# A change to a kernel

A Trainium2 kernel in raw Bass. Each change is traced through the code before it is run; then its result is given, and at the end why.

## The inputs

From the reference program:

~~~python
D_MODEL = 1024
BATCH = 1
SEQ = 512
DEPTH = 2
N_EVEN = (DEPTH + 1) // 2
N_ODD = DEPTH // 2
DN_ALPHA = (2 * DEPTH) ** 0.25
DN_BETA = (8 * DEPTH) ** -0.25
LN_EPS = 1e-5
RWKV_WIDTH = D_MODEL // 2
RWKV_HEAD_DIM = 64
RWKV_HEADS = RWKV_WIDTH // RWKV_HEAD_DIM
W_LORA = 64
A_LORA = 64
G_LORA = 128
RWKV_GN_EPS = 64e-5
RWKV_COLS = 3 * RWKV_WIDTH + W_LORA + A_LORA + G_LORA
RWKV_SPLITS = [RWKV_WIDTH, 2 * RWKV_WIDTH, 3 * RWKV_WIDTH, 3 * RWKV_WIDTH + W_LORA, 3 * RWKV_WIDTH + W_LORA + A_LORA]
LRU_WIDTH = D_MODEL // 2
LRU_BLOCKS = 8
LRU_BLOCK = LRU_WIDTH // LRU_BLOCKS
LRU_C = 8.0
LRU_CONV = 4
EVEN_IN = RWKV_COLS + 2 * LRU_WIDTH
EVEN_MIX = RWKV_WIDTH + LRU_WIDTH
CONF_WIDTH = D_MODEL // 2
CONF_CONV = 31
SSM_INNER = D_MODEL
SSM_HEAD_DIM = 64
SSM_HEADS = SSM_INNER // SSM_HEAD_DIM
SSM_GROUPS = 2
SSM_HEADS_PER_GROUP = SSM_HEADS // SSM_GROUPS
SSM_STATE = 128
SSM_CONV = 4
SSM_CHUNK = 128
SSM_XBC = SSM_INNER + 2 * SSM_GROUPS * SSM_STATE
N_MEM = 256
~~~

The reference program's inputs, by name, type and shape:

~~~text
x: float32 [1, 512, 1024]
mem: float32 [1, 256, 1024]
ev_w_in: float32 [1, 1024, 2816]
ev_mu: float32 [1, 1792]
ev_w0: float32 [1, 512]
ev_w2: float32 [1, 64, 512]
ev_a0: float32 [1, 512]
ev_a2: float32 [1, 64, 512]
ev_g2: float32 [1, 128, 512]
ev_k_k: float32 [1, 512]
ev_k_a: float32 [1, 512]
ev_r_k: float32 [1, 8, 64]
ev_gn_g: float32 [1, 512]
ev_gn_b: float32 [1, 512]
ev_lru_conv_w: float32 [1, 4, 512]
ev_lru_conv_b: float32 [1, 512]
ev_lru_wa: float32 [1, 8, 64, 64]
ev_lru_ba: float32 [1, 512]
ev_lru_wx: float32 [1, 8, 64, 64]
ev_lru_bx: float32 [1, 512]
ev_lru_lam: float32 [1, 512]
ev_w_out: float32 [1, 1024, 1024]
od_w_in: float32 [1, 1024, 3600]
od_cf_conv_w: float32 [1, 31, 512]
od_cf_conv_b: float32 [1, 512]
od_cf_ln_g: float32 [1, 512]
od_cf_ln_b: float32 [1, 512]
od_ssm_conv_w: float32 [1, 4, 1536]
od_ssm_conv_b: float32 [1, 1536]
od_dt_bias: float32 [1, 16]
od_a_log: float32 [1, 16]
od_d_skip: float32 [1, 16]
od_ssm_norm_g: float32 [1, 1024]
od_w_out: float32 [1, 1536, 1024]
xa_wq: float32 [2, 1024, 1024]
xa_wk: float32 [2, 1024, 1024]
xa_wv: float32 [2, 1024, 1024]
xa_wo: float32 [2, 1024, 1024]
ffn_w1: float32 [2, 1024, 4096]
ffn_w2: float32 [2, 4096, 1024]
ln_mix_g: float32 [2, 1024]
ln_mix_b: float32 [2, 1024]
ln_mem_g: float32 [2, 1024]
ln_mem_b: float32 [2, 1024]
ln_ffn_g: float32 [2, 1024]
ln_ffn_b: float32 [2, 1024]
~~~

## The kernel

This version passes the check below. Parts that the changes do not touch are left out, as marked.

~~~python
from collections import deque
from contextlib import ExitStack
import concourse.bass as bass
from concourse import mybir
F32 = mybir.dt.float32
F32R = mybir.dt.float32r
ALU = mybir.AluOpType
ACT = mybir.ActivationFunctionType
AX_X = mybir.AxisListType.X
P = 128
T = 512
D = 1024
KD = D // P
NT = T // P
MEM = 256
HALF = 512
CHUNK = 1024
W_SLOTS = 3
PAD = 4
PW = PAD + T
ALPHA = 4.0 ** 0.25
# ... lines 22 to 25 left out
QUARTERS = 4
# ... lines 27 to 29 left out
SC = 128
NSC = T // SC
CONF_TAPS = 31
POOL_TAPS = 14
DVE_TAPS = CONF_TAPS - POOL_TAPS - 1
CP = 32
# ... lines 36 to 39 left out
PLACE1 = [(("cgate", "cval")[_i % 2], _i // 2) for _i in range(8)] + [("dtin", 0)] + [("xbc", _i) for _i in range(12)] + \
# ... lines 41 to 48 left out
FIRST = {}
_n = 0
for _name, _count in STREAM:
    FIRST[_name] = _n
# ... lines 53 to 58 stand in the diff
             ("ccw", CONF_TAPS * 4), ("ccb", 4), ("clg", 4), ("clb", 4),
             ("scw", 48), ("scb", 12), ("sng", 8), ("dsk", 8), ("lng", 48), ("lnb", 48), ("dtb", 1), ("alog", 1)]
VEC = {}
_n = 0
for _name, _count in VEC_TILES:
# ... lines 64 to 66 left out
TILES = []
for _l in range(2):
    if _l == 0:
# ... lines 70 to 75 left out
        TILES += [("rgt0", 2), ("rtw0", 2), ("rgt1", 2), ("rtw1", 2), ("rg", 4), ("rat0", 2), ("rrho0", 2), ("rat1", 2),
                  ("rrho1", 2)]
        TILES += [("rst", 4), ("ro", 4)]
# ... lines 79 to 95 stand in the diff
    for _q in range(QUARTERS):
        TILES += [(f"up{_l}_{_q}", 8), (f"down{_l}_{_q}", 8)]
    if _l == 0:
        TILES += [("lnt0_2", 8)]
BANK = {}
AFTER = {}
TILE_OWNER = []
_made = {}
_free = deque(range(8))
_last = [None] * 8
for _name, _count in TILES:
    if _name == "free cacc":
        _free.append(BANK["cacc", _count])
        continue
    for _i in range(_made.get(_name, 0), _made.get(_name, 0) + _count):
        _b = _free.popleft()
        BANK[_name, _i] = _b
        AFTER[_name, _i] = _last[_b]
        _last[_b] = (_name, _i + 1)
        TILE_OWNER.append((_name, _i + 1))
        if _name != "cacc":
            _free.append(_b)
    _made[_name] = _made.get(_name, 0) + _count
TILES = [_tile for _tile in TILES if _tile[0] != "free cacc"]
FAMILY, BEFORE = {}, {}
_seen = {}
for _name, _count in TILES:
    _kind = _name.rstrip("0123456789_")
    FAMILY[_name] = _kind
    BEFORE.setdefault(_name, _seen.get(_kind, 0))
    _seen[_kind] = _seen.get(_kind, 0) + _count
GROUP = {"rdec": "rlora", "ra": "rlora", "rg": "rlora", "rgt": "rt", "rtw": "rt", "rat": "rt", "rrho": "rt",
         "cmean": "c", "csum": "c", "crb": "c"}
for _name in "rss rbon rprod rtok rw lru ryt rz rback stok slast sxt sbt scb sst yoff sbc sy rsum rbc".split():
    GROUP[_name] = _name
RELEASED = {("rst", 1): 3, ("rst", 2): 4, ("rst", 3): 7, ("rst", 4): 7,
            ("ro", 1): 3, ("ro", 2): 4, ("ro", 3): 7, ("ro", 4): 8}
MADE = {_kind: [] for _kind in GROUP.values()}
_n = 0
for _name, _i in TILE_OWNER:
# ... lines 136 to 138 left out
def build(nc, x_tok, x_feat, mem_feat, weights, vectors, lora, lru_w, ln_rows, out):
    with ExitStack() as ctx:
        base = (nc.sbuf_base + 31) // 32 * 32
        place = {"at": base}
        def sb(name, shape, dt=F32, at=None):
            size = 4
            for n in shape[1:]:
                size *= n
            if at is None:
                at = place["at"]
                place["at"] = at + (size + 31) // 32 * 32
            return nc.alloc_sbuf_tensor_at(name, shape, dt, offset=at)
# ... lines 151 to 156 left out
        act_hi = sb("act_hi", [P, 12, T], F32R)
        act_lo = sb("act_lo", [P, 12, T], F32R)
        aux_at = place["at"]
# ... lines 160 to 170 left out
        ident = sb("ident", [P, P])
        ones = sb("ones", [P, P])
# ... lines 173 to 182 left out
        identr = sb("identr", [P, P], F32R, at=eye2_at)
        causal = sb("causal", [P, NSC, SC], at=eye2_at + P * 4)
        causalr = sb("causalr", [P, T], F32R, at=eye2_at + P * 4)
        m_scan = sb("m_scan", [P, T])
        small = sb("small", [P, 256])
        lnst = sb("lnst", [P, NT, 12])
        lnmv = sb("lnmv", [P, NT, 2])
# ... lines 190 to 195 stand in the diff
        lru_at = place["at"]
        lru_sb = sb("lru_sb", [P, 8, P])
        p0 = sb("p0", [P, 22, PW], at=aux_at)
# ... lines 199 to 205 left out
        NBT = [pair("nbt0", h_at, 0), pair("nbt1", h_at, 1)]
# ... lines 207 to 220 left out
        SLOT0 = [2, 3, 0, 1, 4, 5, 6, 7]
# ... lines 222 to 239 left out
        p1 = sb("p1", [P, 29, PW], at=aux_at)
        after_p1 = (aux_at + 29 * PW * 4 + 31) // 32 * 32
        cu = sb("cu", [P, 4, CP + T], at=after_p1)
        cacc = sb("cacc", [P, 4, T], at=after_p1 + 4 * (CP + T) * 4)
        cacc2 = sb("cacc2", [P, 2, T], at=gb_at + 4096)
        sconv = sb("sconv", [P, 2, T], at=after_p1 + 4 * (CP + T) * 4 + 8192)
        cprod = sb("cprod", [P, 2, T], at=lru_at)
        sdt = sb("sdt", [16, 2, T], at=lora_at)
# ... lines 248 to 255 stand in the diff
        xdtd = sb("xdtd", [P, 2, HALF], at=h_at + 12288)
        bt = sb("bt", [P, NSC, 256], at=gb_at)
        cbt = sb("cbt", [P, 2, T], at=gb_at + 4096)
        csq = sb("csq", [P, 4, T], at=after_p1)
        mts = sb("mts", [P, 4, T], at=after_p1)
        spill = nc.dram_tensor("spill", [P, NT, D], F32).ap()
        stm = sb("stm", [P, 4, NSC, 16])
        def mt(n):
            return mts[:, n % 4]
        def xdt(c):
# ... lines 266 to 272 stand in the diff
        def S(name):
            if name not in sems:
                sems[name] = ctx.enter_context(nc.semaphore(name))
            return sems[name]
# ... lines 277 to 279 left out
        def bank(stg, i):
            return ps[BANK[stg, i]]
        def of(stg, suffix, n):
            return S(FAMILY[stg] + suffix), BEFORE[stg] + n
        def made(kind, n):
            return S("mixer_mm"), MADE[kind][n - 1]
# ... lines 286 to 294 left out
        def _(sp):
# ... lines 296 to 305 left out
            for c in range(2, N_CHUNKS):
                if c >= W_SLOTS:
                    sp.wait_ge(S("w_split"), c - W_SLOTS + 1)
                sp.dma_start(w_raw[:, c % W_SLOTS], weights[SOURCE[c]]).then_inc(landed[c % W_SLOTS], 16)
# ... lines 310 to 336 left out
        def _(pool):
# ... lines 338 to 353 left out
            pool.tensor_scalar(center[:], bdones[:], -1.0 / RD, None, ALU.mult).then_inc(S("pool_step"), 1)
            fill.n += 1
            pool.wait_ge(S("pool_step"), fill.n)
            pool.tensor_tensor(center[:], center[:], ident[:], ALU.add).then_inc(S("pool_step"), 1)
# ... lines 358 to 390 left out
            pool.memset(small[:, 250:251], GN_EPS).then_inc(S("masks"), 1)
# ... lines 392 to 411 left out
            pool.wait_ge(*made("rprod", 10))
            clear(yt_(0, 2), 0)
            pool.wait_ge(*made("rprod", 20))
            clear(yt_(1, 2), 0)
            for j in range(4):
                pool.wait_ge(S("lru_out"), 2 * j + 2)
                pool.tensor_tensor(lc[:, j], lc[:, j], li[:, j], ALU.mult).then_inc(S("l_gx"), 1)
                if j in (1, 2):
                    for b in range(2):
                        pool.wait_ge(*made("rz", 4 * j - 2 + 2 * b))
                        clear(yt_(b, j + 2), 0)
            for b in range(2):
                pool.wait_ge(*made("ryt", 9 + b))
# ... lines 425 to 429 left out
            fill(m_scan[:].rearrange("p (c t) -> p c t", t=SC)[:, :, 0:1], 0.0)
            fill(causal[:], 0.0)
            sel(causal[:], ALU.is_ge, 0, [[0, NSC], [1, SC]], -1, -1e30)
# ... lines 433 to 440 stand in the diff
                    pool.tensor_tensor(cacc2[:, j % 2], cacc2[:, j % 2], cprod[:, added % 2], ALU.add)\
                        .then_inc(S("c_add"), 1)
                    pool.wait_ge(S("c_add"), added)
            pool.wait_ge(S("h_out"), 16)
            pool.wait_ge(S("s_dtee"), 1)
            for n in range(6):
                c, q = divmod(n, 2)
                pool.wait_ge(S("sxt_out"), n + 1)
                if n >= 2:
                    pool.wait_ge(*made("sst", n - 1))
                cols = slice(q * 512, q * 512 + 512)
                pool.tensor_tensor(xdtd[:, q].rearrange("p (h v) -> p h v", v=64),
                                   xdt(c)[:, cols].rearrange("p (h v) -> p h v", v=64),
                                   bc(stm[:, 2, c, 8 * q:8 * q + 8], 64), ALU.mult).then_inc(S("s_xdtd"), 1)
        @block.tensor
        def _(pe):
            def take(stg, i):
                if AFTER[stg, i]:
                    pe.wait_ge(*out_sem(*AFTER[stg, i]))
                return bank(stg, i)
            def mm3(o, whi, wlo, xhi, xlo, first, last):
# ... lines 462 to 468 stand in the diff
                    s = c % W_SLOTS
                    if k == 0:
                        banks[i] = take(*place[i]) if place else take(stg, i)
                        pe.wait_ge(S("w_split"), c + 1)
                    cols = slice(k * P, k * P + P)
                    last = mm3(banks[i][:, 0:n], w_hi[:, s, cols], w_lo[:, s, cols], xhi[:, k, 0:n], xlo[:, k, 0:n],
                               k == 0, k == KD - 1)
                    if k == KD - 1:
                        last.then_inc(S("chunk_done"), 1)
                first = 0
                if ready:
                    for k in range(KD + 1):
                        if k < KD:
                            pe.wait_ge(*ready(k))
                            piece(0, k)
                        if k:
                            piece(1, k - 1)
                    first = 2
                for i in range(first, count):
                    if i in between:
# ... lines 489 to 494 stand in the diff
                    o = [take(stg, half * tiles + t) for t in range(tiles)]
                    c0 = FIRST[stg] + half * n_half
                    def product(k, t):
                        s, kk = (c0 + k // 2) % W_SLOTS, k % 2
                        cols = slice(kk * HALF, kk * HALF + HALF)
# ... lines 500 to 503 left out
                    for i in range(n_half - together):
                        pe.wait_ge(S("w_split"), c0 + i + 1)
                        for k in (2 * i, 2 * i + 1):
                            if between and half == 0 and k in between:
                                between[k]()
                            if ready and half == 0:
                                pe.wait_ge(*ready(k))
# ... lines 511 to 514 left out
                    for t in range(tiles):
                        for k in range(kts - 2 * together, kts):
                            if ready and half == 0 and t == 0:
                                pe.wait_ge(*ready(k))
# ... lines 519 to 530 left out
            def low_rank(b):
                if b:
                    pe.wait_ge(S("r_ops"), 1)
                else:
                    pe.wait_ge(S("r_lora"), 2)
                    pe.wait_ge(S("masks"), 1)
# ... lines 537 to 720 left out
            def even_back():
                pe.wait_ge(S("ro_out"), 2 * NT)
                for jj in range(4):
# ... lines 724 to 726 left out
                    last.then_inc(S("mixer_mm"), 1)
            def lru():
                pe.wait_ge(S("l_conv"), 4)
                for j in range(4):
                    for m in range(2):
                        o = take("lru", 2 * j + m)
                        pe.matmul(o[:], lru_sb[:, 4 * m + j], lc[:, j], start=True, stop=True)\
                            .then_inc(S("mixer_mm"), 1)
            def even_mixer():
                def project(n):
                    feature_major(IN0[n][0], IN0[n][1], act_hi, act_lo, T,
                                  ready=(lambda k: (S("x_split"), k // 2 + 1)) if n == 0 else None)
# ... lines 739 to 760 left out
                for b in range(2):
                    pe.wait_ge(*out_sem(f"rz{b}_5", 1))
                    transitions(b, 0)
                even_output()
                for b in range(2):
                    transitions(b, 1)
                scan()
# ... lines 768 to 794 stand in the diff
            def dt_tokens():
                pe.wait_ge(S("s_acum"), 1)
                for m in range(2):
# ... lines 798 to 800 left out
                    last.then_inc(S("mixer_mm"), 1)
            def dt_last():
                o = take("slast", 0)
                pe.wait_ge(*out_sem("stok", 2))
                pe.matmul(o[:, 0:64], lastrow[:], stm[:, 1].rearrange("p c h -> p (c h)"), start=True, stop=True)\
                    .then_inc(S("mixer_mm"), 1)
            def values_to_tokens(c):
                pe.wait_ge(S("s_conv"), 8)
                for q in range(2):
                    o = take("sxt", 2 * c + q)
                    for j in range(4):
                        last = pe.transpose(o[:, j * P:j * P + P],
                                            p1[:, XS + 4 * q + j, PAD + c * SC:PAD + c * SC + SC], ident[:])
                    last.then_inc(S("mixer_mm"), 1)
            def keys_to_tokens():
                pe.wait_ge(S("s_conv"), 12)
                for q in range(2):
# ... lines 818 to 823 left out
                    last.then_inc(S("mixer_mm"), 1)
                for g in range(2):
                    o = take("scb", g)
                    for c in range(NSC):
                        cols = slice(PAD + c * SC, PAD + c * SC + SC)
                        last = pe.matmul(o[:, c * SC:c * SC + SC], p1[:, BS + g, cols], p1[:, CS + g, cols],
                                         start=True, stop=True)
                    last.then_inc(S("mixer_mm"), 1)
            def chunk_states(c):
                pe.wait_ge(*out_sem("sbt", c // 2 + 1))
                for g in range(2):
                    pe.wait_ge(S("s_xdtd"), 2 * c + g + 1)
                    o = take("sst", 2 * c + g)
                    pe.matmul(o[:], bt[:, c, g * P:g * P + P], xdtd[:, g], start=True, stop=True)\
                        .then_inc(S("mixer_mm"), 1)
            def from_states(c):
                for g in range(2):
                    pe.wait_ge(*out_sem("sst", 2 * c - 2 + g + 1))
                    o = take("yoff", 2 * c - 2 + g)
                    pe.matmul(o[:], p1[:, CS + g, PAD + c * SC:PAD + c * SC + SC], prev[:, c - 1, g * HALF:g * HALF + HALF],
                              start=True, stop=True).then_inc(S("mixer_mm"), 1)
            def channel_mean():
                o = take("cmean", 0)
                for j in range(4):
# ... lines 848 to 875 stand in the diff
                        pe.wait_ge(S("s_mt"), hd + 1)
                        for c in range(NSC):
                            rows = slice(64 * q, 64 * q + 64)
                            cols = slice(c * SC, c * SC + SC)
                            pe.matmul(o[rows, cols], xdt(c)[:, hd * 64:hd * 64 + 64], mt(hd)[:, cols],
                                      start=(c == 0), stop=False, skip_group_check=True)
                    pe.wait_ge(S("yoff_out"), 4 + hp // 4 + 1)
                    for c in range(1, NSC):
# ... lines 884 to 891 stand in the diff
                n = 3 * l + which
                for t in range(NT):
# ... lines 894 to 902 left out
            def attention(l):
# ... lines 904 to 912 left out
                for hp in range(2):
                    for t in range(NT):
                        o = take(f"s{l}", 4 * hp + t)
                        tok = slice(t * P, t * P + P)
                        for q in range(2):
                            hd = 2 * hp + q
# ... lines 919 to 946 left out
            def mlp(l):
                for q in range(QUARTERS):
                    feature_major(f"up{l}_{q}", 8, act_hi, act_lo, T,
                                  ready=(lambda k: of(f"lnt{l}_1", "_out", k + 1)) if q == 0 else None)
                    token_major(f"down{l}_{q}", NT, KD, aux_hi, aux_lo,
                                ready=lambda k, q=q: of(f"up{l}_{q}", "_lo", k + 1), by_token=q == QUARTERS - 1)
            for l in range(2):
                if l == 0:
# ... lines 955 to 969 stand in the diff
                if l == 0:
                    to_features(0, 2)
        @block.scalar
        def _(act):
            n_split = [0]
            n_step = [0]
            def step(ins):
                n_step[0] += 1
                ins.then_inc(S("act_step"), 1)
                act.wait_ge(S("act_step"), n_step[0])
            counts = {"in_out": 14}
            def done(ins, name):
                counts[name] = counts.get(name, 0) + 1
                ins.then_inc(S(name), 1)
                act.wait_ge(S(name), counts[name])
            def split(upto):
                while n_split[0] < min(upto, N_CHUNKS):
                    c = n_split[0]
                    s = c % W_SLOTS
                    act.wait_ge(landed[s], 16 * (c // W_SLOTS + 1))
                    if c >= W_SLOTS:
                        act.wait_ge(S("chunk_done"), c - W_SLOTS + 1)
                    act.activation(w_hi[:, s], w_raw[:, s], ACT.Copy).then_inc(S("w_hi_done"), 1)
                    n_split[0] += 1
# ... lines 994 to 1244 left out
            def conf_product(n):
                j, k = divmod(n, POOL_TAPS)
                src = cu[:, j, CP - (CONF_TAPS - 1) + k:CP - (CONF_TAPS - 1) + k + T]
                added = (POOL_TAPS - 1) * j + k
                if k == 0:
                    act.wait_ge(S("cval_out"), j + 1)
# ... lines 1251 to 1257 left out
            def conf_first(j):
                act.wait_ge(S("cval_out"), j + 1)
                act.wait_ge(*out_sem(*AFTER["cacc", j]))
                at = CP - (CONF_TAPS - 1) + POOL_TAPS
                done(act.activation(bank("cacc", j)[:], cu[:, j, at:at + T], ACT.Identity, bias=V("ccb", j),
                                    scale=V("ccw", 4 * POOL_TAPS + j)), "c_first")
            def ssd_first(m):
                if m >= 2:
# ... lines 1266 to 1271 stand in the diff
            for i in range(29):
                chunk("in1", i)
                stg, n = PLACE1[i]
                if stg == "cgate":
                    done(act.activation(p1[:, 4 + n, PAD:PW], bank(stg, n)[:], ACT.Sigmoid), "cgate_out")
                elif stg == "dtin":
                    done(act.activation(p1[0:16, DT, PAD:PW], bank(stg, n)[0:16], ACT.Identity,
                                        bias=vec[0:16, VEC["dtb"]:VEC["dtb"] + 1]), "dtin_out")
# ... lines 1280 to 1290 left out
                if i == 8:
                    raw = p1[0:16, DT, PAD:PW]
                    step(act.activation(sdt[:, 0], raw, ACT.Abs))
# ... lines 1294 to 1349 stand in the diff
                    done(act.activation(act_hi[:, i], p1[:, YT1[i], PAD:PW], ACT.Copy), "mix_hi")
            def root(g):
                act.wait_ge(*made("rsum", g + 1))
                at = RROOT + 4 * g
# ... lines 1354 to 1375 stand in the diff
                if i == 7:
                    memory(1)
            attention(1)
            mlp(1)
        @block.vector
        def _(dve):
            n_split = [0]
            n_step = [0]
            def step(ins, lag=0):
                n_step[0] += 1
                ins.then_inc(S("dve_step"), 1)
                if n_step[0] > lag:
                    dve.wait_ge(S("dve_step"), n_step[0] - lag)
            counts = {}
            def done(ins, name):
                counts[name] = counts.get(name, 0) + 1
                ins.then_inc(S(name), 1)
                dve.wait_ge(S(name), counts[name])
            def f(ap):
                return ap.bitcast(F32)
            def split(upto):
                while n_split[0] < min(upto, N_CHUNKS):
                    c = n_split[0]
                    s = c % W_SLOTS
                    dve.wait_ge(S("w_hi_done"), c + 1)
                    dve.tensor_tensor(w_lo[:, s], w_raw[:, s], f(w_hi[:, s]), ALU.subtract).then_inc(S("w_split"), 1)
                    n_split[0] += 1
# ... lines 1403 to 1408 left out
            def tt(o, a, b_, op):
                return dve.tensor_tensor(o, a, b_, op)
            def stt(o, a, s, b_, op0, op1):
                return dve.scalar_tensor_tensor(out=o, in0=a, scalar=s, in1=b_, op0=op0, op1=op1)
            MUL, ADD, SUB = ALU.mult, ALU.add, ALU.subtract
# ... lines 1414 to 1805 left out
            def conf_sum(j):
                dve.wait_ge(S("c_add"), (POOL_TAPS - 1) * (j + 1))
                done(tt(cacc[:, j], bank("cacc", j)[:], cacc2[:, j % 2], ADD), "cacc_out")
            def ssd_conv(m):
                x_, d_ = bank("xbc", m), sconv[:, m % 2]
                dve.wait_ge(S("s_first"), m + 1)
                for k in range(1, 4):
                    ins = stt(d_[:, k:T], x_[:, 0:T - k], V("scw", 12 * (3 - k) + m), d_[:, k:T], MUL, ADD)
                    if k < 3:
                        step(ins)
# ... lines 1816 to 1823 stand in the diff
                for q in range(2):
                    dve.wait_ge(*made("sxt", 2 * c + q + 1))
                    done(tt(by_head(xdt(c)[:, q * HALF:q * HALF + HALF]), by_head(bank("sxt", 2 * c + q)[:]),
                            bc(stm[:, 0, c, 8 * q:8 * q + 8], 64), MUL), "sxt_out")
            def next_state(c):
                for g in range(2):
                    dve.wait_ge(*out_sem("sst", 2 * c - 2 + g + 1))
                    cols = slice(g * HALF, g * HALF + HALF)
                    nxt = by_head(prev[:, c, cols])
                    step(tt(nxt, by_head(prev[:, c - 1, cols]), bc(stm[:, 3, c, 8 * g:8 * g + 8], 64), MUL))
                    dve.wait_ge(*made("sst", 2 * c + g + 1))
                    done(tt(nxt, nxt, by_head(bank("sst", 2 * c + g)[:]), ADD), "sst_out")
            def grown(c):
                dve.wait_ge(S("h_out"), 16)
                for g in range(2):
                    dve.wait_ge(*made("yoff", 2 * c - 2 + g + 1))
# ... lines 1840 to 1843 left out
            for i in range(29):
# ... lines 1845 to 1848 left out
                if 2 <= i < 10 and i % 2 == 0:
                    j = i // 2 - 1
                    dve.wait_ge(S("cgate_out"), j + 1)
                    dve.wait_ge(S("chunk_done"), FIRST["in1"] + i)
                    done(tt(cu[:, j, CP:CP + T], bank("cval", j)[:], p1[:, 4 + j, PAD:PW], MUL), "cval_out")
                if 10 <= i < 22:
# ... lines 1855 to 1904 stand in the diff
                    done(tt(mt(n), mt(n), cbt[:, hp // 4], MUL), "s_mt")
            def rstd(g):
                dve.wait_ge(S("rsum_out"), g + 1)
                root = small[:, RROOT + 4 * g:RROOT + 4 * g + 4]
                done(dve.reciprocal(root, root), "r_rstd")
            def rms(g):
                dve.wait_ge(*made("rbc", g + 1))
                for j in range(4):
                    z_ = p1[:, ZS + 4 * g + j, PAD:PW]
                    done(stt(z_, z_, V("sng", 4 * g + j), bank(f"rbc{g}", 0)[:], MUL, MUL), "mix_f1")
# ... lines 1915 to 1923 stand in the diff
                dve.wait_ge(*made("sy", hp + 1))
                xs, z_ = p1[:, XS + hp, PAD:PW], p1[:, ZS + hp, PAD:PW]
                done(stt(xs, xs, V("dsk", hp), bank(f"sy{hp}", 0)[:], MUL, ADD), "sy_out")
                dve.wait_ge(S("zin_out"), hp + 1)
# ... lines 1928 to 1941 stand in the diff
            for half in range(2):
                for i in range(6):
# ... lines 1944 to 1983 left out
    def tiles(v):
        v = v.reshape(-1, v.shape[-1])
        return v.reshape(v.shape[0] * v.shape[1] // P, P).T
# ... lines 1987 to 1997 left out
    lru = _np.zeros((P, 8, P), _np.float32)
# ... lines 1999 to 2021 left out
~~~

## The check

Each version is built for the chip and then run in the instruction-level simulator with its race detector on. The run must end, and the outputs must be finite and agree with the reference within bounds. A version can fail by a data race, a semaphore race, a deadlock, NaN or inf, wrong values, a read of memory that it has not written, or a refusal by the build. The simulator fills memory that was never written with NaN and refuses most reads of bytes that still belong to an earlier tile.

## Change 1, to the kernel above

~~~diff
--- before.py
+++ after.py
@@ -53,6 +53,9 @@
     _n += _count
 N_CHUNKS = _n
 SOURCE = list(range(N_CHUNKS))
+for _half in range(2):
+    _at = FIRST["out1"] + 6 * _half
+    SOURCE[_at:_at + 6] = [_at + _i for _i in (2, 3, 0, 1, 4, 5)]
 SOURCE[FIRST["in1"]:FIRST["in1"] + 8] = [FIRST["in1"] + _i for _i in (4, 0, 5, 1, 6, 2, 7, 3)]
 VEC_TILES = [("mu", 14), ("w0", 4), ("a0", 4), ("kk", 4), ("ka", 4), ("rk", 4), ("gng", 4), ("gnb", 4),
              ("lcw", 16), ("lcb", 4), ("lba", 4), ("lbx", 4), ("lam", 4),
@@ -79,17 +82,17 @@
         TILES += [("out0", 4), ("rback", 4), ("out0", 4)]
     else:
         INSERTED = {2: [("cacc", 1)], 5: [("cacc", 1)], 8: [("cacc", 1)], 14: [("cacc", 1)],
-                    12: [("free cacc", 0)], 13: [("stok", 2)], 16: [("free cacc", 1)], 18: [("slast", 1)],
+                    12: [("free cacc", 0)], 15: [("stok", 2)], 16: [("free cacc", 1)], 18: [("slast", 1)],
                     20: [("sxt", 2)], 21: [("free cacc", 2), ("sxt", 2)], 22: [("sxt", 2)], 23: [("sxt", 2)],
-                    24: [("sbt", 2), ("scb", 2)], 25: [("free cacc", 3), ("sst", 2), ("cmean", 1)],
-                    26: [("sst", 2), ("yoff", 2)], 27: [("sst", 2), ("csum", 1)], 28: [("yoff", 2), ("crb", 1), ("sbc0", 2)]}
+                    24: [("sbt", 2), ("scb", 2)], 25: [("sst", 2)], 26: [("free cacc", 3), ("sst", 2), ("cmean", 1), ("yoff", 2)],
+                    27: [("sst", 2)], 28: [("yoff", 2)]}
         for _i in range(29):
             TILES += INSERTED.get(_i, []) + [(PLACE1[_i][0], 1)]
-        TILES += [("yoff", 2)]
+        TILES += [("csum", 1), ("yoff", 2), ("sbc0", 2), ("sbc1", 2)]
         for _h in range(8):
-            TILES += [(f"sbc{_h + 1}", 2)] * (_h < 7) + [(f"sy{_h}", 1)]
-            TILES += [("rsum0", 1)] * (_h == 4) + [("rbc0", 1)] * (_h == 6)
-        TILES += [("out1", 4), ("rsum1", 1), ("rbc1", 1), ("out1", 4)]
+            TILES += [(f"sbc{_h + 2}", 2)] * (_h < 6) + [(f"sy{_h}", 1)]
+            TILES += [("crb", 1)] * (_h == 0) + [("rsum0", 1)] * (_h == 1) + [("rsum1", 1)] * (_h == 5) + [("rbc0", 1)] * (_h == 6)
+        TILES += [("out1", 4), ("rbc1", 1), ("out1", 4)]
     TILES += [(f"k{_l}", 8), (f"lnt{_l}_0", 8), (f"v{_l}", 4), (f"q{_l}", 8), (f"s{_l}", 8),
               (f"pt{_l}_0", 4), (f"pt{_l}_1", 4), (f"pv{_l}_0", 4), (f"pv{_l}_1", 4), (f"wo{_l}", 8),
               (f"lnt{_l}_1", 8)]
@@ -190,6 +193,7 @@
         lnsd = sb("lnsd", [P, NT])
         eps = sb("eps", [P, 1])
         omu = sb("omu", [P, 14])
+        heads16 = sb("heads16", [P, 16])
         dend = sb("dend", [P, 2, 2, NRC])
         lora_at = place["at"]
         lora_sb = sb("lora_sb", [P, 2, T])
@@ -248,8 +252,10 @@
         DT, XS, BS, CS, ZS = 8, 9, 17, 19, 21
         YT1 = [0, 1, 2, 3] + [ZS + i for i in range(8)]
         prev = sb("prev", [P, NSC - 1, D], at=aux_at)
-        acum_hi = sb("acum_hi", [16, T], F32R, at=aux_at + 12288)
-        acum_lo = sb("acum_lo", [16, T], F32R, at=aux_at + 14336)
+        from_sums = sb("from_sums", [48, T], at=aux_at + 12288)
+        to_sums = sb("to_sums", [48, T], at=aux_at + 14336)
+        head_sums = [sb("head_sums01", [48, 2, T], at=after_p1 + 4 * (CP + T) * 4 + 8192), sb("head_sums23", [48, 2, T], at=lru_at)]
+        SLOT1 = [4, 5, 6, 7, 0, 1, 2, 3, 8, 9, 10, 11]
         assert 16384 <= 8 * PW * 4
         xdts = [sb("xdt01", [P, 2, D], at=act_at + 16384), sb("xdt23", [P, 2, D], at=act_at + 40960)]
         yoff = sb("yoff", [P, NSC - 1, D], at=h_at)
@@ -266,7 +272,7 @@
             return xdts[c // 2][:, c % 2]
         def done_of(r, c):
             return small[:, r + 16 * c:r + 16 * c + 16]
-        GROWTH, NEGATED, CROOT, RROOT = 0, 64, 202, 206
+        GROWTH, CROOT, RROOT = 0, 202, 206
         assert place["at"] <= nc.sbuf_usable_end and after_p1 + 20992 <= mix_end
         ps = [ctx.enter_context(nc.psum_tensor(f"bank{i}", [P, 512], F32)) for i in range(8)]
         sems = {}
@@ -433,8 +439,15 @@
             pool.tensor_copy(causalr[:], causal[:].rearrange("p c t -> p (c t)")).then_inc(S("pool_step"), 1)
             fill.n += 1
             pool.wait_ge(S("pool_step"), fill.n)
+            pool.tensor_tensor(heads16[:], ident[:, 0:16], ident[:, 32:48], ALU.add).then_inc(S("pool_step"), 1)
+            fill.n += 1
+            pool.wait_ge(S("pool_step"), fill.n)
             pool.tensor_copy(identr[:], ident[:]).then_inc(S("masks"), 1)
             for j in range(4):
+                if j == 2:
+                    pool.wait_ge(S("cval_out"), 4)
+                    pool.memset(to_sums[:], -1.0).then_inc(S("sums_set"), 1)
+                    pool.memset(from_sums[:], 1.0).then_inc(S("sums_set"), 1)
                 for n in range(1, POOL_TAPS):
                     added = (POOL_TAPS - 1) * j + n
                     pool.wait_ge(S("c_prod"), POOL_TAPS * j + n + 1)
@@ -462,7 +475,7 @@
                 pe.matmul(o, whi, xlo, start=first, stop=False)
                 pe.matmul(o, wlo, xhi, start=False, stop=False)
                 return pe.matmul(o, whi, xhi, start=False, stop=last)
-            def feature_major(stg, count, xhi, xlo, n, ready=None, between={}, place=None):
+            def feature_major(stg, count, xhi, xlo, n, ready=None, between={}, inside={}, place=None):
                 banks = {}
                 def piece(i, k):
                     c = FIRST[stg] + i
@@ -489,6 +502,8 @@
                         between[i]()
                     for k in range(KD):
                         piece(i, k)
+                        if i in inside:
+                            inside[i](k)
             def token_major(stg, tiles, kts, xhi, xlo, ready=None, between=None, by_token=False, slot=range(12)):
                 n_half = kts // 2
                 for half in range(2):
@@ -768,27 +783,34 @@
             def decay_rows(hp):
                 for q in range(2):
                     hd = 2 * hp + q
+                    pe.wait_ge(S("s_head"), hd + 1)
                     o = take(f"sbc{hp}", q)
-                    head = identr[0:16, hd:hd + 1].to_broadcast([16, P])
-                    pe.matmul(o[:], head, acum_hi[:], start=True, stop=False)
-                    pe.matmul(o[:], head, acum_lo[:], start=False, stop=False)
-                    pe.matmul(o[:], identr[:], causalr[:], start=False, stop=True).then_inc(S("mixer_mm"), 1)
-            def token_sums(name, tiles):
-                o = take(name, 0)
+                    to_head = head_sums[hp % 2]
+                    for c in range(NSC):
+                        cols = slice(c * SC, c * SC + SC)
+                        pe.matmul(o[:, cols], from_sums[:, cols], to_head[:, q, cols], start=(c == 0), stop=False,
+                                  skip_group_check=True)
+                    pe.matmul(o[:], identr[:], causalr[:], start=False, stop=True, skip_group_check=True)\
+                        .then_inc(S("mixer_mm"), 1)
+            def token_sums(o, tile, j):
                 for c in range(NSC):
-                    for j in range(4):
-                        last = pe.matmul(o[:, c:c + 1], tiles(j)[:, c * SC:c * SC + SC], ones[:, 0:1], start=(j == 0),
-                                         stop=(j == 3))
-                last.then_inc(S("mixer_mm"), 1)
+                    last = pe.matmul(o[:, c:c + 1], tile[:, c * SC:c * SC + SC], ones[:, 0:1],
+                                     start=(j == 0 and c == 0), stop=(j == 3), skip_group_check=True)
+                return last
+            def square_sums(hp):
+                g, j = divmod(hp, 4)
+                if j == 0:
+                    take(f"rsum{g}", 0)
+                pe.wait_ge(S("s_ysq"), hp + 1)
+                last = token_sums(bank(f"rsum{g}", 0), p1[:, XS + hp, PAD:PW], j)
+                if j == 3:
+                    last.then_inc(S("mixer_mm"), 1)
             def across_features(name, at):
                 o = take(name, 0)
                 for c in range(NSC):
                     last = pe.matmul(o[:, c * SC:c * SC + SC], small[:, at + c:at + c + 1].to_broadcast([P, P]), ident[:],
                                      start=True, stop=True)
                 last.then_inc(S("mixer_mm"), 1)
-            def square_sums(g):
-                pe.wait_ge(S("s_ysq"), 4 * g + 4)
-                token_sums(f"rsum{g}", lambda j: p1[:, XS + 4 * g + j, PAD:PW])
             def square_roots(g):
                 pe.wait_ge(S("r_rstd"), g + 1)
                 across_features(f"rbc{g}", RROOT + 4 * g)
@@ -848,28 +870,26 @@
                     pe.wait_ge(S("cacc_out"), j + 1)
                     last = pe.matmul(o[:], ones[:], cacc[:, j], start=(j == 0), stop=(j == 3))
                 last.then_inc(S("mixer_mm"), 1)
-            def at_25():
-                chunk_states(0)
-                channel_mean()
             def at_26():
                 chunk_states(1)
+                channel_mean()
                 from_states(1)
-            def at_27():
-                chunk_states(2)
-                pe.wait_ge(S("c_sq"), 4)
-                token_sums("csum", lambda j: csq[:, j])
-            def at_28():
-                from_states(2)
-                pe.wait_ge(S("c_rstd"), 1)
-                across_features("crb", CROOT)
-                pe.wait_ge(S("s_alo"), 1)
+            def variance(k):
+                if k % 2:
+                    if k == 1:
+                        take("csum", 0)
+                    pe.wait_ge(S("c_sq"), k // 2 + 1)
+                    last = token_sums(bank("csum", 0), csq[:, k // 2], k // 2)
+                    if k == KD - 1:
+                        last.then_inc(S("mixer_mm"), 1)
+            def odd_mixer():
+                from_states(3)
                 pe.wait_ge(S("masks"), 2)
                 decay_rows(0)
-            def odd_mixer():
-                from_states(3)
+                decay_rows(1)
                 for hp in range(8):
-                    if hp < 7:
-                        decay_rows(hp + 1)
+                    if hp < 6:
+                        decay_rows(hp + 2)
                     o = take(f"sy{hp}", 0)
                     for q in range(2):
                         hd = 2 * hp + q
@@ -884,8 +904,11 @@
                         last = pe.matmul(o[:, c * SC:c * SC + SC], yoff[:, c - 1, hp * P:hp * P + P], ident[:],
                                          start=False, stop=(c == NSC - 1), skip_group_check=True)
                     last.then_inc(S("mixer_mm"), 1)
-                    if hp == 4:
-                        square_sums(0)
+                    if hp == 0:
+                        pe.wait_ge(S("c_rstd"), 1)
+                        across_features("crb", CROOT)
+                    if hp:
+                        square_sums(hp - 1)
                     if hp == 6:
                         square_roots(0)
             def to_features(l, which):
@@ -955,15 +978,16 @@
                     even_mixer()
                 else:
                     feature_major("in1", 29, act_hi, act_lo, T, ready=lambda k: of("lnt0_2", "_out", k + 1),
-                                  between={13: dt_tokens, 18: dt_last, 20: lambda: values_to_tokens(0),
+                                  between={15: dt_tokens, 18: dt_last, 20: lambda: values_to_tokens(0),
                                            21: lambda: values_to_tokens(1), 22: lambda: values_to_tokens(2),
-                                           23: lambda: values_to_tokens(3), 24: keys_to_tokens, 25: at_25, 26: at_26,
-                                           27: at_27, 28: at_28}, place=PLACE1)
+                                           23: lambda: values_to_tokens(3), 24: keys_to_tokens, 25: lambda: chunk_states(0),
+                                           26: at_26, 27: lambda: chunk_states(2), 28: lambda: from_states(2)},
+                                  inside={28: variance}, place=PLACE1)
                     odd_mixer()
                 token_major(f"out{l}", NT, 8 if l == 0 else 12, act_hi, act_lo,
                             ready=lambda k, l=l: (S("mix_lo"), 8 * l + k + 1),
-                            between={2: lambda: square_sums(1), 4: lambda: square_roots(1)} if l else {3: even_back},
-                            slot=range(12) if l else SLOT0)
+                            between={1: lambda: square_sums(7), 5: lambda: square_roots(1)} if l else {3: even_back},
+                            slot=SLOT1 if l else SLOT0)
                 attention(l)
                 to_features(l, 1)
                 mlp(l)
@@ -1266,6 +1290,15 @@
                     act.wait_ge(S("s_conv"), m - 1)
                 done(act.activation(sconv[:, m % 2], bank("xbc", m)[:], ACT.Identity, bias=V("scb", m),
                                     scale=V("scw", 36 + m)), "s_first")
+            def head_row(hp):
+                if hp >= 2:
+                    act.wait_ge(*made("sbc", 2 * hp - 2))
+                else:
+                    act.wait_ge(S("masks"), 2)
+                for q in range(2):
+                    hd = 2 * hp + q
+                    done(act.activation(head_sums[hp % 2][:, q], to_sums[:], ACT.Copy, scale=heads16[0:48, hd:hd + 1]),
+                         "s_head")
             def ssd_gate(m):
                 act.wait_ge(S("xbc_out"), m + 1)
                 done(act.activation(p1[:, XS + m, PAD:PW], sconv[:, m % 2], ACT.Silu), "s_conv")
@@ -1294,56 +1327,50 @@
                     step(act.activation(sdt[:, 0], sdt[:, 0], ACT.Exp, scale=-1.0))
                     step(act.activation(small[0:16, 200:201], vec[0:16, VEC["alog"]:VEC["alog"] + 1], ACT.Exp))
                     done(act.activation(sdt[:, 0], sdt[:, 0], ACT.Ln, bias=1.0), "s_sp")
-                if i == 11:
+                if i == 14:
+                    act.wait_ge(S("sums_set"), 2)
                     act.wait_ge(S("s_acum"), 1)
-                    done(act.activation(acum_hi[:], sdt[:, 1], ACT.Copy), "s_ahi")
+                    step(act.activation(to_sums[0:16], sdt[:, 1], ACT.Copy))
+                    done(act.activation(from_sums[32:48], sdt[:, 1], ACT.Copy), "s_sums")
                 if 10 <= i < 22:
                     ssd_gate(i - 10)
                 if i == 17:
                     act.wait_ge(*made("slast", 1))
                     done(act.activation(stm[:, 3], bank("slast", 0)[:, 0:64].rearrange("p (c h) -> p c h", c=NSC),
                                         ACT.Copy), "slast_out")
-                if i == 19:
-                    tokens = stm[:, 1].rearrange("p c h -> p (c h)")
+                if i == 22:
                     act.wait_ge(S("s_dte"), 1)
                     step(act.activation(stm[:, 2], stm[:, 2], ACT.Exp))
                     step(act.activation(stm[:, 3], stm[:, 3], ACT.Exp))
-                    step(act.activation(small[:, GROWTH:GROWTH + 64], tokens, ACT.Exp))
-                    done(act.activation(small[:, NEGATED:NEGATED + 64], tokens, ACT.Copy, scale=-1.0), "s_dtee")
+                    done(act.activation(small[:, GROWTH:GROWTH + 64], stm[:, 1].rearrange("p c h -> p (c h)"), ACT.Exp),
+                         "s_dtee")
                 if i == 23:
                     for q in range(2):
                         act.wait_ge(*made("sbt", q + 1))
                         done(act.activation(bt[:, 2 * q:2 * q + 2].rearrange("p c n -> p (c n)"), bank("sbt", q)[:],
                                             ACT.Copy), "sbt_out")
+                if i == 24:
                     act.wait_ge(S("cacc_out"), 4)
                     for g in range(2):
                         act.wait_ge(*made("scb", g + 1))
                         done(act.activation(cbt[:, g], bank("scb", g)[:], ACT.Copy), "scb_out")
-                if i == 24:
                     for g in range(2):
                         act.wait_ge(*made("sst", g + 1))
                         done(act.activation(prev[:, 0, g * HALF:g * HALF + HALF], bank("sst", g)[:], ACT.Copy), "sst_out")
-                if i == 25:
+                if i == 26:
                     for j in range(4):
                         act.wait_ge(S("c_cent"), j + 1)
                         done(act.activation(csq[:, j], cacc[:, j], ACT.Square), "c_sq")
-                if i == 26:
-                    act.wait_ge(*made("c", 2))
-                    done(act.activation(small[:, CROOT:CROOT + 4], bank("csum", 0)[:, 0:4], ACT.Sqrt, bias=eps[:, 0:1],
-                                        scale=1.0 / 512), "csum_out")
+                if i == 27:
+                    head_row(0)
+                    head_row(1)
             split(FIRST["out1"] + W_SLOTS)
             def decays(hp):
                 for n in (2 * hp, 2 * hp + 1):
                     act.wait_ge(*made("sbc", n + 1))
                     if hp >= 2:
                         act.wait_ge(*made("sy", hp - 1))
-                    for c in range(NSC):
-                        cols = slice(c * SC, c * SC + SC)
-                        at = NEGATED + 16 * c + n
-                        ins = act.activation(mt(n)[:, cols], bank(f"sbc{hp}", n % 2)[:, cols], ACT.Exp,
-                                             bias=small[:, at:at + 1])
-                        if c == NSC - 1:
-                            done(ins, "sbc_out")
+                    done(act.activation(mt(n), bank(f"sbc{hp}", n % 2)[:], ACT.Exp), "sbc_out")
             def mix_hi(first, last):
                 for i in range(first, last):
                     act.wait_ge(S("mix_f1"), i - 3)
@@ -1354,22 +1381,30 @@
                 done(act.activation(small[:, at:at + 4], bank(f"rsum{g}", 0)[:, 0:4], ACT.Sqrt, bias=eps[:, 0:1],
                                     scale=1.0 / 512), "rsum_out")
             act.wait_ge(*made("c", 2))
-            decays(0)
-            decays(1)
-            for j in range(4):
+            done(act.activation(small[:, CROOT:CROOT + 4], bank("csum", 0)[:, 0:4], ACT.Sqrt, bias=eps[:, 0:1],
+                                scale=1.0 / 512), "csum_out")
+            for hp in range(2):
+                decays(hp)
+                head_row(hp + 2)
+            def conf_gate(j):
                 act.wait_ge(S("crb_out"), 1)
                 step(act.activation(cacc[:, j], cacc[:, j], ACT.Silu, bias=V("clb", j), scale=V("clg", j)))
-                done(act.activation(act_hi[:, j], cacc[:, j], ACT.Copy), "mix_hi")
+                done(act.activation(act_hi[:, j], cacc[:, j], ACT.Copy), "conf_hi")
             for hp in range(8):
                 if hp < 6:
                     decays(hp + 2)
+                if hp < 4:
+                    head_row(hp + 4)
                 act.wait_ge(S("s_y"), hp + 1)
                 done(act.activation(p1[:, XS + hp, PAD:PW], p1[:, ZS + hp, PAD:PW], ACT.Square), "s_ysq")
                 if hp == 5:
                     root(0)
+                if hp >= 5:
+                    conf_gate(hp - 5)
             mix_hi(4, 8)
             split(FIRST["out1"] + 1 + W_SLOTS)
             root(1)
+            conf_gate(3)
             mix_hi(8, 12)
             for i in range(12):
                 (chunk if i < 11 else ahead)("out1", i)
@@ -1816,8 +1851,8 @@
                     else:
                         done(ins, "xbc_out")
             def taps_by(i):
-                at = [0, 0, 0, 3, 8, 13, 18, 23, 28, 33]
-                return at[i] if i < 10 else min(33 + 2 * (i - 9) if i < 22 else 57 + 5 * (i - 21), 4 * DVE_TAPS)
+                at = [0, 0, 0, 3, 8, 13, 18, 23, 28, 31]
+                return at[i] if i < 10 else min(31 + 2 * (i - 9) if i < 22 else 55 + 4 * (i - 21), 4 * DVE_TAPS)
             def by_head(ap):
                 return ap.rearrange("p (h v) -> p h v", v=64)
             def values(c):
@@ -1855,50 +1890,41 @@
                     ssd_conv(i - 10)
                 if i:
                     conf_taps(taps_by(i - 1), taps_by(i))
-                if i in (10, 14, 19, 23):
-                    conf_sum((10, 14, 19, 23).index(i))
-                if i == 10:
+                if i in (10, 14, 20, 24):
+                    conf_sum((10, 14, 20, 24).index(i))
+                if i == 9:
                     dve.wait_ge(S("s_sp"), 1)
                     dve.wait_ge(S("masks"), 2)
                     raw = p1[0:16, DT, PAD:PW]
                     step(stt(sdt[:, 0], raw, 0.0, sdt[:, 0], ALU.max, ADD))
                     step(dve.tensor_scalar(raw, sdt[:, 0], small[0:16, 200:201], -1.0, MUL, MUL))
                     done(dve.tensor_tensor_scan(sdt[:, 1], m_scan[0:16], raw, 0.0, MUL, ADD), "s_acum")
-                if i == 13:
-                    dve.wait_ge(S("s_ahi"), 1)
-                    done(tt(acum_lo[:], sdt[:, 1], f(acum_hi[:]), SUB), "s_alo")
-                if i == 14:
+                if i == 15:
                     for m in range(2):
                         dve.wait_ge(*made("stok", m + 1))
                         done(dve.tensor_copy(stm[:, m].rearrange("p c h -> p (c h)"), bank("stok", m)[:, 0:64]),
                              "stok_out")
-                if i == 19:
+                if i == 18:
                     dve.wait_ge(S("slast_out"), 1)
                     done(tt(stm[:, 2], stm[:, 3], stm[:, 1], SUB), "s_dte")
                 if 20 <= i < 24:
                     values(i - 20)
-                if i == 25:
+                if i == 26:
                     dve.wait_ge(*made("c", 1))
                     for j in range(4):
                         ins = stt(cacc[:, j], bank("cmean", 0)[:], -1.0 / 512, cacc[:, j], MUL, ADD)
                         done(ins, "c_cent")
                     done(dve.tensor_copy(small[:, 255:256], small[:, 254:255]), "cmean_out")
-                if i == 26:
                     next_state(1)
                     grown(1)
                 if i == 27:
-                    dve.wait_ge(S("csum_out"), 1)
-                    root = small[:, CROOT:CROOT + 4]
-                    done(dve.reciprocal(root, root), "c_rstd")
                     next_state(2)
                 if i == 28:
                     grown(2)
-                    dve.wait_ge(*made("c", 3))
-                    for j in range(4):
-                        step(tt(cacc[:, j], cacc[:, j], bank("crb", 0)[:], MUL))
-                    done(dve.tensor_copy(small[:, 255:256], small[:, 254:255]), "crb_out")
             split(FIRST["out1"] + W_SLOTS)
             grown(3)
+            dve.wait_ge(S("csum_out"), 1)
+            done(dve.reciprocal(small[:, CROOT:CROOT + 4], small[:, CROOT:CROOT + 4]), "c_rstd")
             def scores(hp):
                 for n in (2 * hp, 2 * hp + 1):
                     dve.wait_ge(S("sbc_out"), n + 1)
@@ -1915,9 +1941,17 @@
                 done(dve.tensor_copy(small[:, 255:256], small[:, 254:255]), "rbc_out")
             def mix_lo(first, last):
                 for i in range(first, last):
-                    dve.wait_ge(S("mix_hi"), 8 + i + 1)
-                    src = cacc[:, i] if i < 4 else p1[:, YT1[i], PAD:PW]
-                    done(tt(act_lo[:, i], src, f(act_hi[:, i]), SUB), "mix_lo")
+                    dve.wait_ge(S("mix_hi"), 8 + i - 3)
+                    done(tt(act_lo[:, i], p1[:, YT1[i], PAD:PW], f(act_hi[:, i]), SUB), "mix_lo")
+            def conf_lo(j):
+                dve.wait_ge(S("conf_hi"), j + 1)
+                done(tt(act_lo[:, j], cacc[:, j], f(act_hi[:, j]), SUB), "mix_lo")
+            def conf_norm(first, last):
+                dve.wait_ge(*made("c", 3))
+                for j in range(first, last):
+                    step(tt(cacc[:, j], cacc[:, j], bank("crb", 0)[:], MUL))
+                if last == 4:
+                    done(dve.tensor_copy(small[:, 255:256], small[:, 254:255]), "crb_out")
             scores(0)
             scores(1)
             for hp in range(8):
@@ -1928,14 +1962,18 @@
                 done(tt(z_, xs, z_, MUL), "s_y")
                 if hp < 6:
                     scores(hp + 2)
-                if 1 <= hp < 5:
-                    mix_lo(hp - 1, hp)
-                if hp == 6:
+                if hp in (1, 2):
+                    conf_norm(2 * hp - 2, 2 * hp)
+                if hp == 5:
                     rstd(0)
             rms(0)
             mix_lo(4, 8)
+            conf_lo(0)
+            conf_lo(1)
+            conf_lo(2)
             split(FIRST["out1"] + 1 + W_SLOTS)
             rstd(1)
+            conf_lo(3)
             rms(1)
             mix_lo(8, 12)
             done(dve.tensor_copy(small[:, 255:256], small[:, 254:255]), "mix_done")
~~~

### Trace

1. Hunks in order.
   - SOURCE reorders the out1 weight chunks.
   - TILES moves stok to 15, cacc 3's free to 26, csum after chunk 28, sbc one pair earlier, crb to head pair 0, rsum0 to 1 and rsum1 to 5.
   - heads16 is new; from_sums and to_sums replace acum_hi/lo; head_sums lie over sconv and cprod; NEGATED goes.
   - Pool: heads16 and two memsets (sums_set).
   - PE: `inside`, new decay_rows, token_sums spread per tile, odd_mixer order, out1 callbacks, SLOT1.
   - ACT: head_row, moved blocks, conf_gate.
   - DVE: taps_by, conf_sum at 20 and 24, moved blocks, conf_norm, conf_lo.

2. Algebra of decay_rows. heads16 column h has ones at rows h and 32+h. to_sums holds acum in rows 0:16 and -1 in the rest; from_sums holds acum in rows 32:48 and 1 in the rest. After scaling, row hd is acum[t] and row 32+hd is -1, so the product is acum[t] - acum[s]. The old bias by NEGATED is thereby replaced. `start=(c == 0)` clears the bank's bits once; chunks 1 to 3 find clear bits in their own columns and overwrite, as the Trainium skill's PSUM page states; the mask then adds. Values are right.

3. Bytes of from_sums and to_sums: aux_at+12288 to +16384. p1 tiles are 2064 bytes, so these are tiles 5 to 7, the gates. Does the memset race with their reader? `pool.wait_ge(S("cval_out"), 4)` follows the last cval multiplication. Tile 8 starts at 16512, clear of them. prev ends at 12288.

4. head_sums01 lies on sconv: the last reader is ssd_gate(11), at ACT's i=21 with a `done` wait; head_row(0) runs at i=27. head_sums23 lies on cprod: ACT passed `act.wait_ge(S("cacc_out"), 4)` at i=24, and conf_sum(3) waited for c_add 52. heads16 is covered by masks 2. Reuse at head_row(2) waits for made sbc 2, after both sbc0 groups. All ordered.

5. Taps: DVE_TAPS is 16, total 64. taps_by(10)=33, (14)=41, (20)=53, (24)=64, enough for the sums 0 to 3 that need 16, 32, 48 and 64. ACT's i=14 wait for sums_set needs Pool past 26 adds, hence conf_products 0 to 27; where those are issued is left out.

6. variance in chunk 28: csum is taken at k=1, after zin7, as TILES lists it, and incremented at k=7, before yoff 4. Order of mixer_mm and order of banks agree.

7. rsum0 is different: square_sums(0) takes it at hp=1, but `if j == 3: last.then_inc(S("mixer_mm"), 1)` falls at square_sums(3), called at hp=4. The bank stays open meanwhile. Can a later tile want that bank before hp=4 finishes it? By then all four cacc banks are freed, and every other tile's bank goes straight back to `_free`, so eight banks rotate strictly, and a tile's predecessor is the eighth tile before it.

8. TILES after rsum0: sbc4_0, sbc4_1, sy2, sbc5_0, sbc5_1, sy3, sbc6_0, sbc6_1. The eighth is sbc6_1, so AFTER["sbc6", 1] = ("rsum0", 1).

9. PE at hp=4 runs `decay_rows(hp + 2)` = decay_rows(6) first. With q=1, `take("sbc6", 1)` waits for out_sem of rsum0. The release comes from root(0) (`"rsum_out"`), which ACT runs at hp=5 after `act.wait_ge(S("s_y"), hp + 1)`, i.e. s_y 6. s_y 6 needs sy5, which PE issues at hp=5, behind the blocked take. square_sums(3), which completes rsum0, stands behind it too. The body of out_sem is left out, but RELEASED, the printed table of exceptions, names only rst and ro. PE and ACT wait on each other for ever, in every timing.

10. A second loop, resting on how MADE is filled. The body of that loop is left out; `made` returns a mixer_mm count per tile, and the loop walks TILE_OWNER, so counts by tile order are the natural reading. Let B be the count after sy1. By tile order rsum0 is B+1, sbc4 B+2 and B+3, sy2 B+4. PE increments sbc4 at B+1 and B+2, sy2 at B+3, sbc5_0 at B+4. So DVE's wait for sy2 needs sbc5_0.

11. sbc5_0's bank: eight tiles before it is crb (crb, sbc3_0, sbc3_1, sy1, rsum0, sbc4_0, sbc4_1, sy2, sbc5_0). Its take waits for crb's release, `"crb_out"`, which conf_norm(2, 4) gives at DVE's hp=2, after that same wait for sy2. On this reading PE stops at hp=3, even before step 9's place.

12. Remaining places. SLOT1 has the conf slots 0 to 3 after slots 4 to 7; DVE increments mix_lo for 4 to 7, then conf_lo 0 to 2, conf_lo 3 after rstd(1), then 8 to 11. ready(k) counts in that order, and SOURCE swaps chunk pairs 0,1 with 2,3 to match. rsum1's increment is late in the same way, but that lies beyond the stop.

13. Weighing: the arithmetic and overlays hold. The open rsum0 bank is asked for again as the eighth tile, before its last sums are issued, and that cycle depends on no timing. It should be met as a deadlock, found either when building or in the run, before any wrong value can be compared.

Verdict before the run: it deadlocks (chance of passing: 4 in 100).

### Result

The version deadlocked.

~~~text
DeadlockException: Deadlock detected!
simulate(): machine quiescent with 25 timeline(s) still parked — deadlock:
  Core 0: PE waits for DVE, DVE waits for PE.
  Core 0: PE is stuck at I-7866 (Matmult, kernel.py:791): crb_out (Sem210) is 0 and must be >= 1. DVE I-16202 (TensorCopy, kernel.py:1954) would add 1, but comes 10 instructions after I-16186, where DVE is stuck.
  Core 0: DVE is stuck at I-16186 (TensorScalarPtr, kernel.py:1447): mixer_mm (Sem117) is 159 and must be >= 160. PE I-7870 (Matmult, kernel.py:793) would add 1, but comes 4 instructions after I-7866, where PE is stuck; 14 more instructions would add to it.
  Core 0: ACT is stuck at I-12969 (Activation, kernel.py:1373): mixer_mm
~~~

## Trying a fix

Steps 10 and 11 found it: PE's I-7866 opens sbc5_0 and lacks crb_out 1; DVE's I-16186 is sy2's read, needing mixer_mm 160 where sy2 gave 159. I-7870 closes sbc5_0. Counts need closing order; step 9's bank, holding; rsum1's count slips alike.

~~~diff
--- before.py
+++ after.py
@@ -93,5 +93,6 @@
             TILES += [(f"sbc{_h + 2}", 2)] * (_h < 6) + [(f"sy{_h}", 1)]
             TILES += [("crb", 1)] * (_h == 0) + [("rsum0", 1)] * (_h == 1) + [("rsum1", 1)] * (_h == 5) + [("rbc0", 1)] * (_h == 6)
-        TILES += [("out1", 4), ("rbc1", 1), ("out1", 4)]
+            TILES += [("free rsum0", 0)] * (_h == 4)
+        TILES += [("out1", 4), ("free rsum1", 0), ("rbc1", 1), ("out1", 4)]
     TILES += [(f"k{_l}", 8), (f"lnt{_l}_0", 8), (f"v{_l}", 4), (f"q{_l}", 8), (f"s{_l}", 8),
               (f"pt{_l}_0", 4), (f"pt{_l}_1", 4), (f"pv{_l}_0", 4), (f"pv{_l}_1", 4), (f"wo{_l}", 8),
@@ -108,6 +109,8 @@
 _last = [None] * 8
 for _name, _count in TILES:
-    if _name == "free cacc":
-        _free.append(BANK["cacc", _count])
+    if _name.startswith("free "):
+        _free.append(BANK[_name[5:], _count])
+        if _name != "free cacc":
+            TILE_OWNER.append((_name[5:], _count + 1))
         continue
     for _i in range(_made.get(_name, 0), _made.get(_name, 0) + _count):
@@ -116,9 +119,10 @@
         AFTER[_name, _i] = _last[_b]
         _last[_b] = (_name, _i + 1)
-        TILE_OWNER.append((_name, _i + 1))
-        if _name != "cacc":
-            _free.append(_b)
+        if _name not in ("rsum0", "rsum1"):
+            TILE_OWNER.append((_name, _i + 1))
+            if _name != "cacc":
+                _free.append(_b)
     _made[_name] = _made.get(_name, 0) + _count
-TILES = [_tile for _tile in TILES if _tile[0] != "free cacc"]
+TILES = [_tile for _tile in TILES if not _tile[0].startswith("free ")]
 FAMILY, BEFORE = {}, {}
 _seen = {}
~~~

rsum0 is now counted after sy4 and rsum1 after sy7, as PE increments them, and their banks leave the rotation until then. With seven banks sbc6_1 follows sbc4_0, which ACT releases at hp=2; rbc1 follows sy6. No cycle remains among printed waits. The left-out MADE loop likely just counts TILE_OWNER in order. The untested tail, conf_gate, conf_lo and the reordered out1 slots, could hide a race or wrong values. Chance of passing: 82 in 100.

The patched version passed the check.

The run confirms that count order and bank rotation now fit together, and that the reordered `out1` slots hold in the simulator; the patched version was not run on a chip. The patch cures the fault and keeps the spread sums. It gives up one rotating bank while each `rsum` tile is open. No run tested the bank holds apart from the count move, so step 9's loop is not proven by itself. Reading the left-out `MADE` loop as following `TILE_OWNER` was a guess, marked likely; the pass agrees with it.

## Why change 1 failed

`made` returns a fixed count of the one semaphore `mixer_mm` for each tile, by the tile's place in `TILE_OWNER` as the left-out `MADE` loop is read here. A wait on that count means the tile only where PE issues the closing increments in that order. Also, PE must not come to take the bank of a group that is still open before it has issued that group's last sums. Keeping the bank out of `_free` until then ensures this.

Before the change, `square_sums` took the bank, summed all four tiles and incremented in one call, at the place where `TILES` listed it. Taking and closing could not part.

A chip would hang too: the Trainium skill's page on debugging hangs names unsatisfiable semaphore waits as a cause. Not run there.

The trace in hindsight. Steps 10 and 11 hold the reported cause, but step 13 ranked another one first. It is false where it picks "The open rsum0 bank is asked for again as the eighth tile" as what is met: PE stopped earlier, on `crb_out`, against DVE rather than ACT.

The bank loop of step 9 is sound on the printed lines but was never reached; the patched version removes it, and the late `rsum1` count of step 12 as well. Step 10 rested on the left-out `MADE` body, and both results agree with its reading. Step 9 rested on `out_sem`, still unseen.

To carry over. When an accumulation group is spread over later iterations, compare where its final increment is now issued with the position that a shared, table-derived semaphore count assumes, and check whether its rotating bank is taken again before that.
